# A change to a kernel

A Trainium2 kernel in Tile. Each change is traced through the code before it is run; then its result is given, and at the end why.

## The inputs

From the reference program:

~~~python
D_MODEL = 1024
BATCH = 1
SEQ = 1024
DEPTH = 1
CHUNK = 64
EPS = 1e-6
N_MOD = 6
D_HGRN = 512
D_S5 = 256
D_LRU = 256
D_MIX = D_HGRN + D_S5 + D_LRU
HGRN_HEADS = 4
HGRN_DK = D_HGRN // HGRN_HEADS
S5_GROUP = 16
S5_GROUPS = D_S5 // S5_GROUP
S5_STATE = 64
S5_DT_MIN = 0.001
S5_DT_MAX = 0.1
LRU_BLOCKS = 4
LRU_BLOCK = D_LRU // LRU_BLOCKS
CONV_W = 4
LRU_C = 8.0
PEER_HEADS = 8
N_KEYS = 128
N_EXPERTS = N_KEYS * N_KEYS
PEER_DQ = 256
PEER_TOPK = 16
PEER_BLOCK = 128
IN_COLS = 4 * D_HGRN + D_S5 + 2 * D_LRU
IN_SPLITS = (D_HGRN, 2 * D_HGRN, 3 * D_HGRN, 4 * D_HGRN, 4 * D_HGRN + D_S5, 4 * D_HGRN + D_S5 + D_LRU)
kernel_name = 'hybrid_hgrn2_s5_rglru_peer_adaln'
~~~

The reference program's inputs, by name, type and shape:

~~~text
x: float32 [1, 1024, 1024]
c: float32 [1, 1024]
w_mod: float32 [1, 1024, 6144]
b_mod: float32 [1, 6144]
g_mix: float32 [1, 1024]
w_in: float32 [1, 1024, 2816]
hgrn_lb_logits: float32 [1, 512]
s5_a_re: float32 [1, 16, 64]
s5_a_im: float32 [1, 16, 64]
s5_b_re: float32 [1, 16, 64, 16]
s5_b_im: float32 [1, 16, 64, 16]
s5_c_re: float32 [1, 16, 16, 64]
s5_c_im: float32 [1, 16, 16, 64]
s5_log_dt: float32 [1, 16]
s5_d: float32 [1, 256]
s5_w_glu: float32 [1, 256, 256]
s5_b_glu: float32 [1, 256]
lru_conv_w: float32 [1, 4, 256]
lru_conv_b: float32 [1, 256]
lru_w_a: float32 [1, 4, 64, 64]
lru_b_a: float32 [1, 256]
lru_w_x: float32 [1, 4, 64, 64]
lru_b_x: float32 [1, 256]
lru_lambda: float32 [1, 256]
g_branch: float32 [1, 1024]
w_out: float32 [1, 1024, 1024]
g_ffn: float32 [1, 1024]
peer_w_q: float32 [1, 1024, 2048]
peer_sub_keys: float32 [1, 2, 128, 128]
peer_u: float32 [1, 16384, 1024]
peer_v: float32 [1, 16384, 1024]
g_final: float32 [1024]
~~~

## The kernel

This version passes the check below.

~~~python
from contextlib import ExitStack
from itertools import chain
import math
import concourse.bass as bass
import concourse.tile as tile
from concourse import mybir
from concourse._compat import with_exitstack
from concourse.masks import make_identity
F32 = mybir.dt.float32
I32 = mybir.dt.int32
U32 = mybir.dt.uint32
U8 = mybir.dt.uint8
F32R = mybir.dt.float32r
AF = mybir.ActivationFunctionType
OP = mybir.AluOpType
AX = mybir.AxisListType
SEQ = 1024
DM = 1024
KT = DM // 128
EPS = 1e-6
BLOCKS = [1, 1, 2, 2, 2]
NTILE = SEQ // 128
DSET = [3, 4, 5]
ND = len(DSET) * 128
TBM = 256
GT = 16
GA = 8
AGB = 8
V_DVE = [5, 5, 8, 0, 0, 0, 8, 8]
PLAN = [("F", 0), ("P", 0, None), ("F", 1), ("F", 2), ("F", 3), ("F", 4), ("P", 1, 0), ("P", 2, 1), ("D",),
        ("P", 6, 2), ("P", 7, 6), ("P", None, 7), ("E",)]
NH = 4
HP = 8
TOPK = 16
NK = 128
CANDS = [(a, TOPK // (a + 1)) for a in range(TOPK)]
NCAND = sum(n for _, n in CANDS)
NEG = -3.0e38
COL_Q, COL_F, COL_I, COL_G, COL_U, COL_X, COL_Z = 0, 512, 1024, 1536, 2048, 2304, 2560
VECS = [("c", 8), ("b_mod", 48), ("g_mix", 8), ("g_branch", 8), ("g_ffn", 8), ("hgrn_lb_logits", 4),
        ("s5_d", 2), ("s5_b_glu", 2), ("lru_conv_b", 2), ("lru_b_a", 2), ("lru_b_x", 2),
        ("lru_lambda", 2), ("lru_conv_w", 8), ("s5_a_re", 8), ("s5_a_im", 8)]
@with_exitstack
def trunk(ctx, tc, x, c, w_mod, b_mod, g_mix, w_in, hgrn_lb_logits, s5_a_re, s5_a_im, s5_b_re, s5_b_im,
          s5_c_re, s5_c_im, s5_log_dt, s5_d, s5_w_glu, s5_b_glu, lru_conv_w, lru_conv_b,
          lru_w_a, lru_b_a, lru_w_x, lru_b_x, lru_lambda, g_branch, w_out, g_ffn,
          peer_w_q, peer_sub_keys, peer_u, peer_v, g_final, out):
    nc = tc.nc
    V, S, G, P_, D = nc.vector, nc.scalar, nc.gpsimd, nc.tensor, nc.sync
    src = {"c": c, "b_mod": b_mod, "g_mix": g_mix, "g_branch": g_branch, "g_ffn": g_ffn,
           "hgrn_lb_logits": hgrn_lb_logits, "s5_d": s5_d, "s5_b_glu": s5_b_glu, "lru_conv_b": lru_conv_b,
           "lru_b_a": lru_b_a, "lru_b_x": lru_b_x, "lru_lambda": lru_lambda, "lru_conv_w": lru_conv_w,
           "s5_a_re": s5_a_re, "s5_a_im": s5_a_im}
    x, w_mod, w_in, w_out, w_q = x[0], w_mod[0], w_in[0], w_out[0], peer_w_q[0]
    u_tab, v_tab, out = peer_u[0], peer_v[0], out[0]
    keep = ctx.enter_context(tc.tile_pool(name="keep", bufs=1))
    pk_ = ctx.enter_context(tc.tile_pool(name="pk", bufs=2))
    rp = ctx.enter_context(tc.tile_pool(name="rp", bufs=6))
    rctx, fctx = ExitStack(), ExitStack()
    sm = rctx.enter_context(tc.tile_pool(name="sm", bufs=2))
    ps = fctx.enter_context(tc.tile_pool(name="ps", bufs=4, space=bass.MemoryType.PSUM))
    ph = fctx.enter_context(tc.tile_pool(name="ph", bufs=2, space=bass.MemoryType.PSUM))
    pa = fctx.enter_context(tc.tile_pool(name="pa", bufs=1, space=bass.MemoryType.PSUM))
    const = fctx.enter_context(tc.tile_pool(name="const", bufs=1))
    wp = fctx.enter_context(tc.tile_pool(name="wp", bufs=3))
    xp = fctx.enter_context(tc.tile_pool(name="xp", bufs=2))
    hp_ = fctx.enter_context(tc.tile_pool(name="hp", bufs=2))
    pp = fctx.enter_context(tc.tile_pool(name="pp", bufs=1))
    t4 = fctx.enter_context(tc.tile_pool(name="t4", bufs=1))
    t2 = fctx.enter_context(tc.tile_pool(name="t2", bufs=3))
    sfp = fctx.enter_context(tc.tile_pool(name="sf", bufs=2))
    def bank():
        return ps.tile([128, 512], F32, name="bank")
    def T4():
        return t4.tile([128, 1024], F32, name="t4")
    def T2():
        return t2.tile([128, 512], F32, name="t2")
    def TS():
        return t2.tile([128, 512], F32, name="s5", bufs=5)
    def tile_n(pool, name, shape, n, **kw):
        return pool.tile([128] + shape[:-1] + [TBM], F32, name=name, **kw)[(slice(None),) * len(shape) + (slice(0, n),)]
    def mm(o, l, r, st, sp):
        P_.matmul(o, l, r, start=st, stop=sp)
    ident = keep.tile([128, 128], F32, name="ident")
    make_identity(nc, ident)
    ones = const.tile([128, 128], F32, name="ones")
    V.memset(ones, 1.0)
    epsc = keep.tile([128, 1], F32, name="epsc")
    V.memset(epsc, EPS)
    iof = keep.tile([128, 128], F32, name="iof")
    G.iota(iof, [[1, 128]], base=0, channel_multiplier=0, allow_small_or_imprecise_dtypes=True)
    rows = TS()[:, 0:128]
    V.memset(rows, 0.0)
    col = {}
    r0 = 0
    for nm, n in VECS:
        ap = src[nm]
        if nm == "lru_conv_w":
            ap = ap[0].rearrange("w (k p) -> (w k) p", p=128)
        elif nm in ("s5_a_re", "s5_a_im"):
            ap = ap[0].rearrange("(k two) s -> k (two s)", two=2)
        else:
            ap = ap.rearrange("o (k p) -> (o k) p", p=128)
        S.dma_start(out=rows[r0:r0 + n], in_=ap)
        col[nm] = r0
        r0 += n
    cols = const.tile([128, 128], F32, name="cols")
    b0 = bank()
    P_.transpose(b0[:, 0:128], rows, ident)
    V.tensor_copy(cols, b0[:, 0:128])
    def cv(nm, i=0, n=None):
        a = col[nm] + i
        return cols[:, a:a + (1 if n is None else n)]
    cond = const.tile([128, KT], F32, name="cond")
    S.activation(cond, cv("c", 0, 8), AF.Silu)
    mod = const.tile([128, 48], F32, name="mod")
    def load_w(w, c0):
        t = wp.tile([128, KT, 128], F32, name="w")
        D.dma_start(out=t, in_=w[:, c0:c0 + 128].rearrange("(k p) n -> p k n", p=128))
        return t
    def load_w2(w, k0, c0):
        t = wp.tile([128, 2, 512], F32, name="w")
        D.dma_start(out=t, in_=w[k0 * 128:(k0 + 2) * 128, c0:c0 + 512].rearrange("(k p) n -> p k n", p=128))
        return t
    def mod_rows(a):
        pm = bank()
        for k0 in range(0, KT, 2):
            w = load_w2(w_mod, k0, a * 128)
            for k in range(2):
                mm(pm, cond[:, k0 + k:k0 + k + 1].to_broadcast([128, 128]), w[:, k], k0 + k == 0, k0 + k == KT - 1)
        return pm
    def mod_cols(a):
        pm = mod_rows(a)
        for i in range(4):
            jk = TS()[:, 0:128]
            V.scalar_tensor_tensor(jk, pm[:, i * 128:i * 128 + 128], 1.0, ident, op0=OP.mult, op1=OP.mult,
                                   accum_out=mod[:, a + i:a + i + 1])
        V.tensor_tensor(mod[:, a:a + 4], mod[:, a:a + 4], cv("b_mod", a, 4), OP.add)
    for a in (0, 4, 8, 12):
        mod_cols(a)
    gmod = const.tile([128, KT], F32, name="gmod")
    V.scalar_tensor_tensor(gmod, mod[:, 8:16], 1.0, cv("g_mix", 0, 8), op0=OP.add, op1=OP.mult)
    def load_x(t):
        xt = xp.tile([128, DM], F32, name="xt")
        D.dma_start(out=xt, in_=x[t * 128:(t + 1) * 128])
        return xt
    def rstd_rows(ss, n, p=""):
        sm_ = pk_ if p else sfp
        r = sm_.tile([128, 1], F32, name=p + "rs")
        S.activation(r, ss, AF.Sqrt, bias=epsc, scale=1.0 / n)
        r2 = sm_.tile([128, 1], F32, name=p + "rs2")
        V.reciprocal(r2, r)
        return r2
    def rstd_newton(ss, n):
        nw = pk_.tile([128, 3], F32, name="nw")
        a, y, t = [nw[:, i:i + 1] for i in range(3)]
        V.tensor_scalar(a, ss, 1.0 / n, EPS, op0=OP.mult, op1=OP.add)
        V.tensor_single_scalar(t.bitcast(I32), a.bitcast(I32), 1, OP.arith_shift_right)
        V.tensor_scalar(y.bitcast(I32), t.bitcast(I32), -1.0, float(0x5F3759DF), op0=OP.mult, op1=OP.add)
        for _ in range(4):
            V.scalar_tensor_tensor(t, y, a, y, op0=OP.mult, op1=OP.mult)
            V.tensor_scalar(t, t, -0.5, 1.5, op0=OP.mult, op1=OP.add)
            V.tensor_tensor(y, y, t, OP.mult)
        return y
    def sumsq(xt, scr, p=""):
        ss = (pk_ if p else sfp).tile([128, 1], F32, name=p + "ss")
        S.activation(scr, xt, AF.Square, accum_out=ss)
        return ss
    it_ = t2.tile([128, 512], I32, name="s5", bufs=5)[:, 0:128]
    G.iota(it_, [[1, 128]], base=0, channel_multiplier=0)
    is_ = t2.tile([128, 512], I32, name="s5", bufs=5)[:, 0:128]
    G.iota(is_, [[0, 128]], base=0, channel_multiplier=1)
    xr_ = t2.tile([128, 512], I32, name="s5", bufs=5)[:, 0:128]
    V.tensor_tensor(xr_, it_, is_, OP.bitwise_xor)
    xf = TS()[:, 0:128]
    V.tensor_copy(xf, xr_)
    sf = TS()[:, 0:128]
    V.tensor_tensor(sf, it_, is_, OP.is_ge)
    xm = TS()[:, 0:128]
    V.scalar_tensor_tensor(xm, xf, 1.0, sf, op0=OP.add, op1=OP.mult)
    masks = const.tile([128, 8, 128], U8, name="masks")
    lo, hi = TS()[:, 0:128], None
    V.tensor_single_scalar(masks[:, 0], xm, 1.0, OP.is_equal)
    for m in range(7):
        b = 1 << m
        V.tensor_single_scalar(lo, xm, float(b + 1), OP.is_ge)
        V.scalar_tensor_tensor(masks[:, m + 1], xm, float(2 * b + 1), lo, op0=OP.is_lt, op1=OP.mult)
    lbt = const.tile([128, 4, 4], F32, name="lbt")
    lg = cv("hgrn_lb_logits", 0, 4)
    V.tensor_tensor(lbt[:, 0], lg, lg, OP.subtract)
    S.activation(lbt[:, 1], lbt[:, 0], AF.Exp)
    V.reciprocal(lbt[:, 2], lbt[:, 1])
    V.tensor_tensor(lbt[:, 3], lbt[:, 1], lbt[:, 2], OP.mult)
    lb = const.tile([128, 4], F32, name="lb")
    V.tensor_tensor(lb, lbt[:, 3], lbt[:, 3], OP.subtract)
    lb1 = const.tile([128, 4], F32, name="lb1")
    V.tensor_scalar(lb1, lb, -1.0, 1.0, op0=OP.mult, op1=OP.add)
    bd = const.tile([128, 4, 128], F32, name="bd")
    V.memset(bd, 0.0)
    for q in range(2):
        for e in range(2):
            S.dma_start(out=bd[64 * e:64 * e + 64, q, 64 * e:64 * e + 64], in_=lru_w_a[0, 2 * q + e])
            S.dma_start(out=bd[64 * e:64 * e + 64, 2 + q, 64 * e:64 * e + 64], in_=lru_w_x[0, 2 * q + e])
    sp = const.tile([128, 8, 2], F32, name="sp")
    lam = cv("lru_lambda", 0, 2)
    S.activation(sp[:, 0], lam, AF.Abs)
    S.activation(sp[:, 1], sp[:, 0], AF.Exp, scale=-1.0)
    V.tensor_scalar(sp[:, 2], sp[:, 1], 1.0, None, op0=OP.add)
    S.activation(sp[:, 3], sp[:, 2], AF.Ln)
    V.tensor_scalar(sp[:, 4], sp[:, 2], -1.0, 1e-30, op0=OP.add, op1=OP.max)
    V.reciprocal(sp[:, 5], sp[:, 4])
    V.tensor_tensor(sp[:, 5], sp[:, 5], sp[:, 3], OP.mult)
    V.tensor_tensor(sp[:, 5], sp[:, 5], sp[:, 1], OP.mult)
    V.tensor_single_scalar(sp[:, 6], sp[:, 2], 1.0, OP.is_equal)
    V.tensor_tensor(sp[:, 6], sp[:, 6], sp[:, 1], OP.mult)
    V.tensor_tensor(sp[:, 5], sp[:, 5], sp[:, 6], OP.add)
    V.tensor_scalar(sp[:, 7], lam, -1.0, 0.0, op0=OP.mult, op1=OP.max)
    V.tensor_tensor(sp[:, 7], sp[:, 7], sp[:, 5], OP.add)
    spp = const.tile([128, 2], F32, name="spp")
    spn = const.tile([128, 2], F32, name="spn")
    V.tensor_scalar(spp, sp[:, 7], 8.0, None, op0=OP.mult)
    V.tensor_scalar(spn, sp[:, 7], -8.0, None, op0=OP.mult)
    CW = [6.28125, 0.0019350051879882812, 3.0199159819567e-07]
    MAGIC = 12582912.0
    PI = 3.1415925
    def reduce_angle(a, n, tmp):
        V.tensor_scalar(tmp, a, 1.0 / (2.0 * math.pi), MAGIC, op0=OP.mult, op1=OP.add)
        V.tensor_scalar(tmp, tmp, MAGIC, None, op0=OP.subtract)
        for k in CW:
            V.scalar_tensor_tensor(a, tmp, -k, a, op0=OP.mult, op1=OP.add)
        V.tensor_scalar(a, a, PI, -PI, op0=OP.min, op1=OP.max)
    halfpi = const.tile([128, 1], F32, name="halfpi")
    V.memset(halfpi, math.pi / 2)
    def sincos(s_out, c_out, a, tmp):
        S.activation(s_out, a, AF.Sin)
        S.activation(tmp, a, AF.Abs)
        S.activation(c_out, tmp, AF.Sin, bias=halfpi, scale=-1.0)
    ld = const.tile([8, 2], F32, name="ld")
    S.dma_start(out=ld, in_=s5_log_dt.rearrange("o (k two) -> (o k) two", two=2))
    ldx = TS()[0:8, 0:128].rearrange("p (a b) -> p a b", a=2)
    V.tensor_copy(ldx, ld.unsqueeze(2).to_broadcast([8, 2, 64]))
    b1 = bank()
    P_.transpose(b1[:, 0:8], ldx.rearrange("k a b -> k (a b)"), ident[0:8, 0:8])
    z5 = const.tile([128, 16, 8], F32, name="z5")
    dtc, lre, lim, mag, th, sn, cs, tq, abr, abi, den, nr, zr_, zi_, ta, tb_ = [z5[:, i] for i in range(16)]
    S.activation(dtc, b1[:, 0:8], AF.Exp)
    V.tensor_single_scalar(lre, cv("s5_a_re", 0, 8), -1e-4, OP.min)
    V.tensor_copy(lim, cv("s5_a_im", 0, 8))
    V.tensor_tensor(mag, lre, dtc, OP.mult)
    S.activation(mag, mag, AF.Exp)
    V.tensor_tensor(th, lim, dtc, OP.mult)
    reduce_angle(th, 8, tq)
    sincos(sn, cs, th, tq)
    V.tensor_tensor(abr, mag, cs, OP.mult)
    V.tensor_tensor(abi, mag, sn, OP.mult)
    V.tensor_tensor(den, lre, lre, OP.mult)
    V.tensor_tensor(ta, lim, lim, OP.mult)
    V.tensor_tensor(den, den, ta, OP.add)
    V.reciprocal(den, den)
    V.tensor_scalar(nr, abr, 1.0, None, op0=OP.subtract)
    V.tensor_tensor(zr_, nr, lre, OP.mult)
    V.tensor_tensor(ta, abi, lim, OP.mult)
    V.tensor_tensor(zr_, zr_, ta, OP.add)
    V.tensor_tensor(zr_, zr_, den, OP.mult)
    V.tensor_tensor(zi_, abi, lre, OP.mult)
    V.tensor_tensor(ta, nr, lim, OP.mult)
    V.tensor_tensor(zi_, zi_, ta, OP.subtract)
    V.tensor_tensor(zi_, zi_, den, OP.mult)
    bre = TS()[:, 0:128].rearrange("p (k c) -> p k c", c=16)
    bim = TS()[:, 0:128].rearrange("p (k c) -> p k c", c=16)
    for t, a in ((bre, s5_b_re), (bim, s5_b_im)):
        S.dma_start(out=t, in_=a[0].rearrange("(k two) s c -> (two s) k c", two=2))
    bT = const.tile([128, 2, 8, 128], F32, name="bT")
    G.memset(bT, 0.0)
    zrb = zr_.unsqueeze(2).to_broadcast([128, 8, 16])
    zib = zi_.unsqueeze(2).to_broadcast([128, 8, 16])
    for ri in range(2):
        t1 = TS()[:, 0:128].rearrange("p (k c) -> p k c", c=16)
        t2_ = TS()[:, 0:128].rearrange("p (k c) -> p k c", c=16)
        V.tensor_tensor(t1, bre if ri == 0 else bim, zrb, OP.mult)
        V.tensor_tensor(t2_, bim if ri == 0 else bre, zib, OP.mult)
        bx = TS()[:, 0:256].rearrange("p (k e c) -> p k e c", e=2, c=16)
        V.memset(bx, 0.0)
        for e in range(2):
            pr = slice(64 * e, 64 * e + 64)
            V.tensor_tensor(bx[pr, :, e, :], t1[pr], t2_[pr], OP.subtract if ri == 0 else OP.add)
        bxf = bx.rearrange("p k e c -> p (k e c)")
        bb = bank()
        for q in range(2):
            P_.transpose(bb[:, q * 128:q * 128 + 128], bxf[:, q * 128:q * 128 + 128], ident)
        for k in range(8):
            pr = slice(32 * (k % 4), 32 * (k % 4) + 32)
            V.tensor_copy(bT[pr, ri, k], bb[pr, (k // 4) * 128:(k // 4) * 128 + 128])
    cT = const.tile([128, 2, 2, 128], F32, name="cT")
    for ri, a in ((0, s5_c_re), (1, s5_c_im)):
        cx = TS()[:, 0:256].rearrange("p (q e s) -> p q e s", q=2, e=2)
        V.memset(cx, 0.0)
        for g in range(16):
            S.dma_start(out=cx[16 * (g % 8):16 * (g % 8) + 16, g // 8, g % 2, :], in_=a[0, g])
        bb = bank()
        for q in range(2):
            P_.transpose(bb[:, q * 128:q * 128 + 128], cx[:, q].rearrange("p e s -> p (e s)"), ident)
        V.tensor_scalar(cT[:, ri], bb[:, 0:256].rearrange("p (q s) -> p q s", q=2),
                        1.0 if ri == 0 else -1.0, None, op0=OP.mult)
    tau = TS()[:, 0:128]
    G.iota(tau, [[1, 128]], base=1, channel_multiplier=0, allow_small_or_imprecise_dtypes=True)
    rotc = const.tile([128, 8, 128], F32, name="rotc")
    rots = const.tile([128, 8, 128], F32, name="rots")
    for half in range(2):
        angf, atf = TS(), TS()
        for k in range(4):
            kk = 4 * half + k
            V.tensor_scalar(angf[:, k * 128:k * 128 + 128], tau, th[:, kk:kk + 1], None, op0=OP.mult)
        reduce_angle(angf, 512, atf)
        kq = slice(4 * half, 4 * half + 4)
        sincos(rots[:, kq].rearrange("p k t -> p (k t)"), rotc[:, kq].rearrange("p k t -> p (k t)"), angf, atf)
    wglu = const.tile([128, 2, 256], F32, name="wglu")
    S.dma_start(out=wglu, in_=s5_w_glu[0].rearrange("(k p) n -> p k n", p=128))
    skT = const.tile([128, 2, 128], F32, name="skT")
    sk = TS()[:, 0:256].rearrange("p (a d) -> p a d", a=2)
    S.dma_start(out=sk, in_=peer_sub_keys[0].rearrange("a k d -> k a d"))
    bb = bank()
    for a in range(2):
        P_.transpose(bb[:, a * 128:a * 128 + 128], sk[:, a], ident)
    V.tensor_copy(skT, bb[:, 0:256].rearrange("p (a d) -> p a d", a=2))
    io50 = sm.tile([128, NCAND], F32, name="io50")
    G.iota(io50, [[1, NCAND]], base=0, channel_multiplier=0, allow_small_or_imprecise_dtypes=True)
    gfin = keep.tile([128, DM], F32, name="gfin")
    S.dma_start(out=gfin, in_=g_final.rearrange("(o d) -> o d", o=1).to_broadcast([128, DM]))
    state = const.tile([128, NH, 128], F32, name="state")
    V.memset(state, 0.0)
    s5s = const.tile([128, 2, 8], F32, name="s5s")
    V.memset(s5s, 0.0)
    xc_tail = const.tile([128, 2, 3], F32, name="xc_tail")
    V.memset(xc_tail, 0.0)
    lru_h = const.tile([128, 2], F32, name="lru_h")
    V.memset(lru_h, 0.0)
    bcast = {}
    x1d = tc.dram_tile([SEQ, DM], F32, name="x1d")
    h2r = tc.dram_tile([SEQ, DM], F32, name="h2r")
    h2d = tc.dram_tile([128, KT, ND], F32, name="h2d")
    gd = tc.dram_tile([ND // GT, 128, NK, GT], F32, name="gd")
    gff = const.tile([128, KT], F32, name="gff")
    def bc_row(nm, a):
        t = (keep if nm == "gt2" else const).tile([128, DM], F32, name=nm)
        for half in range(2):
            hs = slice(half * 512, half * 512 + 512)
            c0 = a * 128 + half * 512
            br = T2()
            D.dma_start(out=br, in_=b_mod[:, c0:c0 + 512].to_broadcast([128, 512]))
            V.tensor_tensor(t[:, hs], mod_rows(a + 4 * half), br, OP.add)
        bcast[nm] = t
    def late_mod():
        bc_row("gt1", 16)
        for a in (24, 28, 32, 36):
            mod_cols(a)
        V.scalar_tensor_tensor(gff, mod[:, 32:40], 1.0, cv("g_ffn", 0, 8), op0=OP.add, op1=OP.mult)
    def branch_norm(y, ks, n):
        TB = y[0].shape[-1]
        sq = [None] * len(ks)
        pb = bank()
        for i, k in enumerate(ks):
            s_ = t2.tile([128, TBM], F32, name="sq", bufs=1)[:, 0:TB]
            S.activation(s_, y[k], AF.Square)
            mm(pb[:, 0:TB], ones, s_, i == 0, i == len(ks) - 1)
        r = t2.tile([128, TBM], F32, name="rb", bufs=1)[:, 0:TB]
        S.activation(r, pb[:, 0:TB], AF.Sqrt, bias=epsc, scale=1.0 / n)
        V.reciprocal(r, r)
        for k in ks:
            V.scalar_tensor_tensor(y[k], y[k], cv("g_branch", k), r, op0=OP.mult, op1=OP.mult)
    def norm_T(xt, hT, j, sc_, sh_):
        xn = T4()
        r = rstd_rows(sumsq(xt, xn), DM)
        S.activation(xn, xt, AF.Copy, scale=r)
        for half in range(2):
            bk = bank()
            for k in range(4):
                kk = 4 * half + k
                P_.transpose(bk[:, k * 128:k * 128 + 128], xn[:, kk * 128:kk * 128 + 128], ident)
            for k in range(4):
                kk = 4 * half + k
                S.activation(hT[:, kk, j * 128:j * 128 + 128], bk[:, k * 128:k * 128 + 128], AF.Identity,
                             bias=sh_[:, kk:kk + 1], scale=sc_[:, kk:kk + 1])
    def front(t0, xts):
        NT = len(xts)
        TB = 128 * NT
        hT = tile_n(hp_, "hT", [KT, TB], TB)
        for j in range(NT):
            norm_T(xts[j], hT, j, gmod, mod[:, 0:8])
        def proj(c0):
            w = load_w(w_in, c0)
            bk = bank()
            for k in range(KT):
                mm(bk[:, 0:TB], w[:, k], hT[:, k], k == 0, k == KT - 1)
            return bk[:, 0:TB]
        f = tile_n(pp, "f", [NH, TB], TB)
        q = tile_n(pp, "q", [NH, TB], TB)
        kk_ = tile_n(pp, "kk_", [NH, TB], TB)
        v = pp.tile([128, TBM // 128, 512], F32, name="v")
        u = tile_n(pp, "u", [2, TB], TB)
        xc = pp.tile([128, 2, TBM + 3], F32, name="xc")[:, :, 0:TB + 3]
        zg = tile_n(pp, "zg", [2, TB], TB)
        for h in range(NH):
            S.activation(f[:, h], proj(COL_F + 128 * h), AF.Sigmoid)
        for h in range(NH):
            S.activation(f[:, h], f[:, h], AF.Identity, bias=lb[:, h:h + 1], scale=lb1[:, h:h + 1])
        S.activation(kk_, f, AF.Identity, bias=ones[:, 0:1], scale=-1.0)
        for h in range(NH):
            S.activation(q[:, h], proj(COL_Q + 128 * h), AF.Silu)
        vb = [bank() for _ in range(NT)]
        for k0 in range(0, KT, 2):
            w = load_w2(w_in, k0, COL_I)
            for j in range(NT):
                for k in range(2):
                    mm(vb[j], hT[:, k0 + k, j * 128:j * 128 + 128], w[:, k], k0 + k == 0, k0 + k == KT - 1)
        for j in range(NT):
            S.copy(v[:, j], vb[j])
        V.tensor_copy(xc[:, :, 0:3], xc_tail)
        for i in range(2):
            S.copy(u[:, i], proj(COL_U + 128 * i))
        for i in range(2):
            S.copy(xc[:, i, 3:], proj(COL_X + 128 * i))
        V.tensor_copy(xc_tail, xc[:, :, TB:TB + 3])
        for i in range(2):
            S.activation(zg[:, i], proj(COL_Z + 128 * i), AF.Gelu_apprx_tanh)
        E_ = G if t0 > 0 else V
        def s5_parts():
            ys = tile_n(t2, "ys", [2, TB], TB, bufs=1)
            for cc in range(NT):
                cs_ = slice(cc * 128, cc * 128 + 128)
                for qg in range(2):
                    yield
                    kq = slice(4 * qg, 4 * qg + 4)
                    wr, wi, zr, zi, t_ = [t2.tile([128, 4, 128], F32, name="s5", bufs=5) for _ in range(5)]
                    pb = [bank().rearrange("p (k t) -> p k t", k=4) for _ in range(2)]
                    for j in range(4):
                        for ri in range(2):
                            mm(pb[ri][:, j], bT[:, ri, 4 * qg + j], u[:, qg, cs_], True, True)
                    V.tensor_tensor(wr, pb[0], rotc[:, kq], OP.mult)
                    V.tensor_tensor(t_, pb[1], rots[:, kq], OP.mult)
                    V.tensor_tensor(wr, wr, t_, OP.add)
                    V.tensor_tensor(wi, pb[1], rotc[:, kq], OP.mult)
                    V.tensor_tensor(t_, pb[0], rots[:, kq], OP.mult)
                    V.tensor_tensor(wi, wi, t_, OP.subtract)
                    for k in range(4):
                        kk = 4 * qg + k
                        for ri, (zz, ww) in enumerate(((zr, wr), (zi, wi))):
                            V.tensor_tensor_scan(zz[:, k], mag[:, kk:kk + 1].to_broadcast([128, 128]), ww[:, k],
                                                 s5s[:, ri, kk:kk + 1], OP.mult, OP.add)
                    E_.tensor_tensor(wr, zr, rotc[:, kq], OP.mult)
                    E_.tensor_tensor(t_, zi, rots[:, kq], OP.mult)
                    E_.tensor_tensor(wr, wr, t_, OP.subtract)
                    E_.tensor_tensor(wi, zr, rots[:, kq], OP.mult)
                    E_.tensor_tensor(t_, zi, rotc[:, kq], OP.mult)
                    E_.tensor_tensor(wi, wi, t_, OP.add)
                    V.tensor_copy(s5s[:, 0, kq], wr[:, :, 127])
                    V.tensor_copy(s5s[:, 1, kq], wi[:, :, 127])
                    py = bank()
                    for j in range(4):
                        js = slice(32 * j, 32 * j + 32)
                        mm(py[js, 0:128], cT[:, 0, qg, js], wr[:, j], True, False)
                        mm(py[js, 0:128], cT[:, 1, qg, js], wi[:, j], False, True)
                    V.scalar_tensor_tensor(ys[:, qg, cs_], u[:, qg, cs_], cv("s5_d", qg), py[:, 0:128],
                                           op0=OP.mult, op1=OP.add)
            yield
            S.activation(ys, ys, AF.Gelu_apprx_tanh)
            for qo in range(2):
                pg = bank()
                for qi in range(2):
                    mm(pg[:, 0:TB], wglu[:, qi, qo * 128:qo * 128 + 128], ys[:, qi], qi == 0, qi == 1)
                S.activation(u[:, qo], pg[:, 0:TB], AF.Sigmoid, bias=cv("s5_b_glu", qo))
            V.tensor_tensor(u, u, ys, OP.mult)
        def lru_parts():
            xv = tile_n(t2, "lr", [2, TB], TB, bufs=4)
            ga = tile_n(t2, "lr", [2, TB], TB, bufs=4)
            gi = tile_n(t2, "lr", [2, TB], TB, bufs=4)
            aw = tile_n(t2, "lr", [2, TB], TB, bufs=4)
            for i in range(2):
                V.tensor_scalar(xv[:, i], xc[:, i, 0:TB], cv("lru_conv_w", i), cv("lru_conv_b", i),
                                op0=OP.mult, op1=OP.add)
                for w in range(1, 4):
                    V.scalar_tensor_tensor(xv[:, i], xc[:, i, w:w + TB], cv("lru_conv_w", 2 * w + i), xv[:, i],
                                           op0=OP.mult, op1=OP.add)
            yield
            for i in range(2):
                pg = bank()
                mm(pg[:, 0:TB], bd[:, i], xv[:, i], True, True)
                mm(pg[:, TB:2 * TB], bd[:, 2 + i], xv[:, i], True, True)
                S.activation(ga[:, i], pg[:, 0:TB], AF.Sigmoid, bias=cv("lru_b_a", i))
                S.activation(gi[:, i], pg[:, TB:2 * TB], AF.Sigmoid, bias=cv("lru_b_x", i))
            for i in range(2):
                S.activation(aw[:, i], ga[:, i], AF.Tanh, scale=spp[:, i:i + 1])
                S.activation(ga[:, i], ga[:, i], AF.Exp, scale=spn[:, i:i + 1])
            yield
            V.tensor_tensor(gi, gi, xv, OP.mult)
            V.tensor_scalar(xv, aw, 1.0, None, op0=OP.add)
            V.reciprocal(xv, xv)
            V.tensor_tensor(aw, aw, xv, OP.mult)
            S.activation(aw, aw, AF.Sqrt, scale=2.0)
            V.tensor_tensor(gi, gi, aw, OP.mult)
            for i in range(2):
                V.tensor_tensor_scan(xv[:, i], ga[:, i], gi[:, i], lru_h[:, i:i + 1], OP.mult, OP.add)
                V.tensor_copy(lru_h[:, i:i + 1], xv[:, i, TB - 1:TB])
            V.tensor_tensor(zg, xv, zg, OP.mult)
            yield
        yh = f
        cks = [slice(cc * 128, cc * 128 + 128) for cc in range(NT)]
        scT = []
        for cc in range(NT):
            sc_ = t2.tile([128, NH, 128], F32, name="scT", bufs=2)
            G.memset(sc_, 0.0)
            scT.append(sc_)
        def level(m):
            for cc in range(NT):
                pk = ph.tile([128, NH, 128], F32, name="pk")
                for h in range(NH):
                    mm(pk[:, h], kk_[:, h, cks[cc]], q[:, h, cks[cc]], True, True)
                V.copy_predicated(scT[cc], masks[:, m].unsqueeze(1).to_broadcast([128, NH, 128]), pk)
        parts = chain(lru_parts(), s5_parts())
        level(0)
        next(parts, None)
        V.tensor_tensor(q, q, f, OP.mult)
        pr = f
        for m in range(7):
            level(m + 1)
            next(parts, None)
            bs = 1 << m
            n = TB // (2 * bs)
            qv = q.rearrange("p h (n e b) -> p h n e b", e=2, b=bs)[:, :, :, 1]
            kv = kk_.rearrange("p h (n e b) -> p h n e b", e=2, b=bs)[:, :, :, 0]
            prv = pr.rearrange("p h (n e) -> p h n e", e=2)
            prn = sfp.tile([128, NH, TBM // (2 * bs)], F32, name=f"pr{m}", bufs=1)[:, :, 0:n]
            if bs == 1:
                qv, kv = qv[:, :, :, 0], kv[:, :, :, 0]
                V.tensor_tensor(qv, qv, prv[:, :, :, 0], OP.mult)
                V.tensor_tensor(kv, kv, prv[:, :, :, 1], OP.mult)
            else:
                V.tensor_tensor(qv, qv, prv[:, :, :, 0].unsqueeze(3).to_broadcast([128, NH, n, bs]), OP.mult)
                V.tensor_tensor(kv, kv, prv[:, :, :, 1].unsqueeze(3).to_broadcast([128, NH, n, bs]), OP.mult)
            V.tensor_tensor(prn, prv[:, :, :, 0], prv[:, :, :, 1], OP.mult)
            pr = prn
        for cc in range(NT):
            cs_ = cks[cc]
            po = bank()
            for h in range(NH):
                hs = slice(h * 128, h * 128 + 128)
                mm(po[:, hs], v[:, cc, hs], scT[cc][:, h], True, False)
                mm(po[:, hs], state[:, h], q[:, h, cs_], False, True)
            pt = bank()
            for h in range(NH):
                P_.transpose(pt[:, h * 128:h * 128 + 128], kk_[:, h, cs_], ident)
            kt = T2()
            S.copy(kt, pt)
            pst = bank()
            for h in range(NH):
                hs = slice(h * 128, h * 128 + 128)
                mm(pst[:, hs], kt[:, hs], v[:, cc, hs], True, True)
            for h in range(NH):
                V.scalar_tensor_tensor(state[:, h], state[:, h], pr[:, h, cc:cc + 1], pst[:, h * 128:h * 128 + 128],
                                       op0=OP.mult, op1=OP.add)
            sq = T2()
            S.activation(sq, po, AF.Square)
            o_ = T2()
            S.copy(o_, po)
            pn = bank()
            mm(pn, ones, sq, True, True)
            rn = T2()
            S.activation(rn, pn, AF.Sqrt, bias=epsc, scale=1.0 / 128)
            V.reciprocal(rn, rn)
            V.tensor_tensor(yh[:, :, cs_], o_.rearrange("p (h t) -> p h t", h=NH),
                            rn.rearrange("p (h t) -> p h t", h=NH), OP.mult)
        for _ in parts:
            pass
        g = tile_n(pp, "q", [NH, TB], TB)
        for h in range(NH):
            S.activation(g[:, h], proj(COL_G + 128 * h), AF.Silu)
        V.tensor_tensor(yh, yh, g, OP.mult)
        y = [yh[:, h] for h in range(NH)] + [u[:, i] for i in range(2)] + [zg[:, i] for i in range(2)]
        if t0 == 0:
            late_mod()
        branch_norm(y, [0, 1, 2, 3], 512)
        branch_norm(y, [4, 5], 256)
        branch_norm(y, [6, 7], 256)
        for half in range(2):
            po = [bank() for _ in range(NT)]
            for k0 in range(0, KT, 2):
                w = load_w2(w_out, k0, half * 512)
                for j in range(NT):
                    for k in range(2):
                        mm(po[j], y[k0 + k][:, j * 128:j * 128 + 128], w[:, k], k0 + k == 0, k0 + k == KT - 1)
            hs = slice(half * 512, half * 512 + 512)
            for j in range(NT):
                t = T2()
                V.tensor_tensor(t, po[j], bcast["gt1"][:, hs], OP.mult)
                V.tensor_tensor(xts[j][:, hs], xts[j][:, hs], t, OP.add)
        h2s = []
        h2T = tile_n(hp_, "hT", [KT, TB], TB)
        for j in range(NT):
            D.dma_start(out=x1d[(t0 + j) * 128:(t0 + j + 1) * 128], in_=xts[j])
            norm_T(xts[j], h2T, j, gff, mod[:, 24:32])
            if t0 + j in DSET:
                tk = DSET.index(t0 + j) * 128
                D.dma_start(out=h2d[:, :, tk:tk + 128], in_=h2T[:, :, j * 128:j * 128 + 128])
                h2s.append(None)
                continue
            h2 = T4()
            for half in range(2):
                bk = bank()
                for k in range(4):
                    kk = 4 * half + k
                    P_.transpose(bk[:, k * 128:k * 128 + 128], h2T[:, kk, j * 128:j * 128 + 128], ident)
                S.copy(h2[:, half * 512:half * 512 + 512], bk)
            D.dma_start(out=h2r[(t0 + j) * 128:(t0 + j + 1) * 128], in_=h2)
            h2s.append(None)
        vals = [sm.tile([128, 16, TOPK], F32, name="vals", bufs=2) for _ in range(NT)]
        inds = [sm.tile([128, 16, TOPK], U32, name="inds", bufs=2) for _ in range(NT)]
        for hpi in range(2 * HP):
            w = load_w(w_q, hpi * 128)
            bk = bank()
            for k in range(KT):
                mm(bk[:, 0:TB], w[:, k], h2T[:, k], k == 0, k == KT - 1)
            qT = t2.tile([128, TBM], F32, name="qT", bufs=2)[:, 0:TB]
            S.copy(qT, bk[:, 0:TB])
            bs = bank()
            for j in range(NT):
                mm(bs[:, j * 128:j * 128 + 128], qT[:, j * 128:j * 128 + 128], skT[:, hpi % 2], True, True)
            sc = t2.tile([128, TBM], F32, name="sc", bufs=2)[:, 0:TB]
            S.copy(sc, bs[:, 0:TB])
            for j in range(NT):
                sj = sc[:, j * 128:j * 128 + 128]
                top16(vals[j][:, hpi], inds[j][:, hpi], sj, 128)
        res = []
        for j in range(NT):
            res.append(route(vals[j], inds[j], E_))
        return h2s, res
    def top16(vo, io, s_, n):
        rest = sm.tile([128, n], F32, name=f"rest{n}")
        V.max(vo[:, 0:8], s_)
        V.max_index(io[:, 0:8], vo[:, 0:8], s_)
        V.match_replace(rest, vo[:, 0:8], s_, NEG)
        V.max(vo[:, 8:16], rest)
        V.max_index(io[:, 8:16], vo[:, 8:16], rest)
    def route(vals, inds, E_):
        vv = vals.rearrange("p (h e) k -> p h e k", e=2)
        fi = sm.tile([128, 16, TOPK], F32, name="fi", bufs=1)
        V.tensor_copy(fi, inds)
        fv = fi.rearrange("p (h e) k -> p h e k", e=2)
        V.tensor_scalar(fv[:, :, 0], fv[:, :, 0], float(NK), None, op0=OP.mult)
        cand = sm.tile([128, HP, NCAND], F32, name="cand", bufs=1)
        cidx = sm.tile([128, HP, NCAND], F32, name="cidx", bufs=1)
        o = 0
        for a, n in CANDS:
            if n > 1:
                for dst, s_ in ((cand, vv), (cidx, fv)):
                    V.tensor_tensor(dst[:, :, o:o + n], s_[:, :, 1, 0:n],
                                    s_[:, :, 0, a:a + 1].to_broadcast([128, HP, n]), OP.add)
                o += n
        m = NCAND - o
        for dst, s_ in ((cand, vv), (cidx, fv)):
            V.tensor_tensor(dst[:, :, o:], s_[:, :, 0, TOPK - m:], s_[:, :, 1, 0:1].to_broadcast([128, HP, m]), OP.add)
        best = sm.tile([128, HP, TOPK], F32, name="best", bufs=1)
        pos = sm.tile([128, HP, TOPK], U32, name="pos", bufs=1)
        for h in range(HP):
            top16(best[:, h], pos[:, h], cand[:, h], NCAND)
        pf = sm.tile([128, HP, TOPK], F32, name="pf", bufs=1)
        V.tensor_copy(pf, pos)
        ef = sm.tile([128, HP, TOPK], F32, name="ef", bufs=1)
        for h in range(HP):
            oh = sm.tile([128, TOPK, NCAND], F32, name="oh", bufs=1)
            V.tensor_tensor(oh, io50.unsqueeze(1).to_broadcast([128, TOPK, NCAND]),
                            pf[:, h].unsqueeze(2).to_broadcast([128, TOPK, NCAND]), OP.is_equal)
            E_.tensor_tensor(oh, oh, cidx[:, h].unsqueeze(1).to_broadcast([128, TOPK, NCAND]), OP.mult)
            V.tensor_reduce(ef[:, h], oh, AX.X, OP.add)
        eid = pk_.tile([128, HP * TOPK], I32, name="eid", bufs=NTILE - 1)
        V.tensor_copy(eid, ef.rearrange("p h k -> p (h k)"))
        gate = pk_.tile([128, HP, TOPK], F32, name="gate", bufs=NTILE - 1)
        V.tensor_tensor(gate, best, best[:, :, 0:1].to_broadcast([128, HP, TOPK]), OP.subtract)
        S.activation(gate, gate, AF.Exp)
        gs = sm.tile([128, HP], F32, name="gs")
        V.tensor_reduce(gs, gate, AX.X, OP.add)
        V.reciprocal(gs, gs)
        V.tensor_tensor(gate, gate, gs.unsqueeze(2).to_broadcast([128, HP, TOPK]), OP.mult)
        return eid, gate
    NS = HP * TOPK
    class Tok:
        pass
    def u_start(t, h2, eid, gate):
        o = Tok()
        o.t, o.h2, o.eid, o.gate = t, h2, eid, gate
        o.act = pk_.tile([128, NS], F32, name="act", bufs=3)
        if t not in DSET:
            o.h2 = pk_.tile([128, DM], F32, name="h2", bufs=2)
            S.dma_start(out=o.h2, in_=h2r[t * 128:(t + 1) * 128])
        return o
    def gates(j, dp, gps):
        _, _, eid, gate = toks[DSET[j]]
        ti = dp.tile([128, 2, NS], I32, name="ti", bufs=1)
        V.tensor_single_scalar(ti[:, 0], eid, 7, OP.arith_shift_right)
        V.tensor_single_scalar(ti[:, 1], eid, 127, OP.bitwise_and)
        tf = dp.tile([128, 2, NS], F32, name="tf", bufs=1)
        V.tensor_copy(tf, ti)
        bk = gps.tile([128, 4, 128], F32, name="gk")
        P_.transpose(bk[:, 0], tf[:, 0], ident)
        P_.transpose(bk[:, 1], tf[:, 1], ident)
        P_.transpose(bk[:, 2], gate.rearrange("p h k -> p (h k)"), ident)
        tT = dp.tile([128, 3, NS], F32, name="tT")
        S.copy(tT[:, 0], bk[:, 0])
        S.copy(tT[:, 1], bk[:, 1])
        S.copy(tT[:, 2], bk[:, 2])
        for c in range(128 // GT):
            stg = dp.tile([128, NK, GT], F32, name="stg")
            for q in range(GT // 4):
                pg = gps.tile([128, 4, 128], F32, name="gk")
                for i in range(4):
                    t = c * GT + q * 4 + i
                    ts = slice(t, t + 1)
                    o2 = dp.tile([128, 128], F32, name="o2", bufs=3)
                    V.tensor_scalar(o2, iof, tT[:, 1, ts], None, op0=OP.is_equal)
                    o1 = dp.tile([128, 128], F32, name="o1", bufs=3)
                    V.tensor_scalar(o1, iof, tT[:, 0, ts], tT[:, 2, ts], op0=OP.is_equal, op1=OP.mult)
                    mm(pg[:, i], o2, o1, True, True)
                S.copy(stg[:, :, q * 4:q * 4 + 4].rearrange("p a t -> p t a"), pg)
            D.dma_start(out=gd[j * (128 // GT) + c], in_=stg)
    def dense():
        fctx.close()
        rctx.close()
        dv = ctx.enter_context(tc.tile_pool(name="dv", bufs=2))
        nt = len(DSET)
        dk = ctx.enter_context(tc.tile_pool(name="dk", bufs=1))
        dp = ctx.enter_context(tc.tile_pool(name="dp", bufs=2))
        dps = ctx.enter_context(tc.tile_pool(name="dps", bufs=1, space=bass.MemoryType.PSUM))
        with tc.tile_pool(name="gps", bufs=4, space=bass.MemoryType.PSUM) as gps:
            for j in range(nt):
                gates(j, dp, gps)
        pd = ctx.enter_context(tc.tile_pool(name="pd", bufs=1, space=bass.MemoryType.PSUM))
        acc = [pd.tile([128, DM], F32, name=f"acc{j}") for j in range(nt)]
        hh = dk.tile([128, KT, ND], F32R, name="hh")
        hl = dk.tile([128, KT, ND], F32R, name="hl")
        for k in range(KT):
            hr = dp.tile([128, ND], F32, name="ag", bufs=AGB)
            D.dma_start(out=hr, in_=h2d[:, k])
            S.copy(hh[:, k], hr)
            V.tensor_tensor(hl[:, k], hr, hh[:, k].bitcast(F32), OP.subtract)
        for g in range(NK):
            rs_ = slice(g * 128, g * 128 + 128)
            un = dp.tile([128, DM], F32, name="un", bufs=3)
            D.dma_start(out=un, in_=u_tab[rs_])
            vn = dv.tile([128, DM], F32, name="vn", bufs=3)
            D.dma_start(out=vn, in_=v_tab[rs_])
            if g % GA == 0:
                gt = dp.tile([128, ND // GT, GA, GT], F32, name="gt")
                D.dma_start(out=gt, in_=gd[:, :, g:g + GA].rearrange("c p a t -> p c a t"))
            uh = dp.tile([128, KT, 128], F32R, name="uh")
            ul = dp.tile([128, KT, 128], F32R, name="ul")
            for half in range(2):
                ks = slice(4 * half, 4 * half + 4)
                bk = dps.tile([128, 4, 128], F32, name="T")
                for k in range(4):
                    kk = 4 * half + k
                    P_.transpose(bk[:, k], un[:, kk * 128:kk * 128 + 128], ident)
                S.copy(uh[:, ks], bk)
                V.tensor_tensor(ul[:, ks], bk, uh[:, ks].bitcast(F32), OP.subtract)
            pA = dps.tile([128, 512], F32, name="A")[:, 0:ND]
            for k in range(KT):
                mm(pA, uh[:, k], hh[:, k], k == 0, False)
                mm(pA, ul[:, k], hh[:, k], False, False)
                mm(pA, uh[:, k], hl[:, k], False, k == KT - 1)
            ag = dp.tile([128, ND], F32, name="ag", bufs=AGB)
            S.activation(ag, pA, AF.Gelu_apprx_tanh)
            agv = ag.rearrange("p (c t) -> p c t", t=GT)
            V.tensor_tensor(agv, agv, gt[:, :, g % GA], OP.mult)
            wh = dp.tile([128, ND], F32R, name="wh")
            S.copy(wh, ag)
            wl = dp.tile([128, ND], F32R, name="wl")
            V.tensor_tensor(wl, ag, wh.bitcast(F32), OP.subtract)
            vh = dv.tile([128, DM], F32R, name="vh")
            S.copy(vh, vn)
            vl = dv.tile([128, DM], F32R, name="vl")
            G.tensor_tensor(vl, vn, vh.bitcast(F32), OP.subtract)
            for j in range(nt):
                js = slice(j * 128, j * 128 + 128)
                for half in range(2):
                    hs = slice(half * 512, half * 512 + 512)
                    mm(acc[j][:, hs], wh[:, js], vh[:, hs], g == 0, False)
                    mm(acc[j][:, hs], wh[:, js], vl[:, hs], False, False)
                    mm(acc[j][:, hs], wl[:, js], vh[:, hs], False, g == NK - 1)
        dense.end = acc, dp, dv
    def dense_end():
        acc, dp, dv = dense.end
        for j in range(len(DSET)):
            tmp = dp.tile([128, DM], F32, name="un", bufs=3)
            V.tensor_tensor(tmp, acc[j], bcast["gt2"], OP.mult)
            finish(DSET[j], tmp, dv.tile([128, DM], F32, name="vn", bufs=3))
    def u_slot(o, k):
        ur = rp.tile([128, DM], F32, name="row")
        G.indirect_dma_start(out=ur, out_offset=None, in_=u_tab,
                             in_offset=bass.IndirectOffsetOnAxis(ap=o.eid[:, k:k + 1], axis=0))
        V.scalar_tensor_tensor(ur, ur, 1.0, o.h2, op0=OP.mult, op1=OP.mult, accum_out=o.act[:, k:k + 1])
    def v_start(o):
        o.wgt = pk_.tile([128, NS], F32, name="wgt")
        S.activation(o.wgt, o.act, AF.Gelu_apprx_tanh)
        V.tensor_tensor(o.wgt, o.wgt, o.gate.rearrange("p h k -> p (h k)"), OP.mult)
        o.acc = pa.tile([128, DM], F32, name="acc") if V_DVE[o.t] < 8 else None
        o.fin = pk_.tile([128, DM], F32, name="fin", bufs=1)
        on_dve = lambda k: k % 8 < V_DVE[o.t]
        o.dv = on_dve
        o.on_pe = [k for k in range(NS) if not on_dve(k)]
        o.on_dve = [k for k in range(NS) if on_dve(k)]
    def v_slot(o, k):
        vr = rp.tile([128, DM], F32, name="row")
        G.indirect_dma_start(out=vr, out_offset=None, in_=v_tab,
                             in_offset=bass.IndirectOffsetOnAxis(ap=o.eid[:, k:k + 1], axis=0))
        if o.dv(k):
            if k == o.on_dve[0]:
                V.tensor_scalar(o.fin, vr, o.wgt[:, k:k + 1], None, op0=OP.mult)
            else:
                V.scalar_tensor_tensor(o.fin, vr, o.wgt[:, k:k + 1], o.fin, op0=OP.mult, op1=OP.add)
            return
        dg = pk_.tile([128, 128], F32, name="dg", bufs=3)
        S.activation(dg, ident, AF.Copy, scale=o.wgt[:, k:k + 1])
        for half in range(2):
            hs = slice(half * 512, half * 512 + 512)
            mm(o.acc[:, hs], dg, vr[:, hs], k == o.on_pe[0], k == o.on_pe[-1])
    def v_end(o):
        t, tmp = o.t, o.fin
        if o.acc is not None:
            V.tensor_tensor(tmp, tmp, o.acc, OP.add)
        V.tensor_tensor(tmp, tmp, bcast["gt2"], OP.mult)
        finish(t, tmp, rp.tile([128, DM], F32, name="row"))
    def finish(t, tmp, xt):
        S.dma_start(out=xt, in_=x1d[t * 128:(t + 1) * 128])
        V.tensor_tensor(tmp, tmp, xt, OP.add)
        r = rstd_newton(sumsq(tmp, xt, "f"), DM)
        V.scalar_tensor_tensor(tmp, tmp, r, gfin, op0=OP.mult, op1=OP.mult)
        S.dma_start(out=out[t * 128:(t + 1) * 128], in_=tmp)
    blocks, t0 = [], 0
    for n in BLOCKS:
        blocks.append((t0, n))
        t0 += n
    toks = {}
    def run_front(b):
        t0, n = blocks[b]
        xts = [load_x(t0 + j) for j in range(n)]
        h2s, res = front(t0, xts)
        for j in range(n):
            toks[t0 + j] = (t0 + j, h2s[j], *res[j])
        if b == 0:
            bc_row("gt2", 40)
    def phase(tu, tv):
        o = v = None
        if tu is not None:
            o = toks[tu] = u_start(*toks[tu])
        if tv is not None:
            v = toks[tv]
            v_start(v)
        for k in range(NS):
            if o is not None:
                u_slot(o, k)
            if v is not None:
                v_slot(v, k)
        if v is not None:
            v_end(v)
    for step in PLAN:
        if step[0] == "F":
            run_front(step[1])
        elif step[0] == "D":
            dense()
        elif step[0] == "E":
            dense_end()
        else:
            phase(step[1], step[2])
_INS = ['x', 'c', 'w_mod', 'b_mod', 'g_mix', 'w_in', 'hgrn_lb_logits', 's5_a_re', 's5_a_im', 's5_b_re', 's5_b_im',
        's5_c_re', 's5_c_im', 's5_log_dt', 's5_d', 's5_w_glu', 's5_b_glu', 'lru_conv_w', 'lru_conv_b',
        'lru_w_a', 'lru_b_a', 'lru_w_x', 'lru_b_x', 'lru_lambda', 'g_branch', 'w_out', 'g_ffn',
        'peer_w_q', 'peer_sub_keys', 'peer_u', 'peer_v', 'g_final']
_OUTS = [((1, 1024, 1024), 'float32')]
def kernel(**inputs):
    import numpy as _np
    import concourse.bacc as _bacc
    import concourse.tile as _tile
    from concourse import mybir as _mybir
    from concourse.bass_utils import run_bass_kernel_spmd as _run
    nc = _bacc.Bacc("TRN2", target_bir_lowering=False, num_devices=1)
    arrays, args = {}, []
    for name in _INS:
        a = _np.ascontiguousarray(inputs[name])
        arrays[f"in_{name}_dram"] = a
        args.append(nc.dram_tensor(f"in_{name}_dram", a.shape, _mybir.dt.from_np(a.dtype), kind="ExternalInput").ap())
    for i, (shape, dtype) in enumerate(_OUTS):
        dt = _mybir.dt.from_np(_np.dtype(dtype))
        args.append(nc.dram_tensor(f"out_{i}_dram", shape, dt, kind="ExternalOutput").ap())
    with _tile.TileContext(nc, schedule_with_timeline_sim=True) as tc:
        trunk(tc, *args)
    r = _run(nc, [arrays], core_ids=[0])
    got = tuple(r.results[0][f"out_{i}_dram"] for i in range(len(_OUTS)))
    return got[0]
~~~

## The check

Each version is built for the chip and then run in the instruction-level simulator with its race detector on. The run must end, and the outputs must be finite and agree with the reference within bounds. A version can fail by a data race, a semaphore race, a deadlock, NaN or inf, wrong values, a read of memory that it has not written, or a refusal by the build. The simulator fills memory that was never written with NaN and refuses most reads of bytes that still belong to an earlier tile. Tile gives a tile its slot at its first write; tiles of one tag take their slots in the order in which the code first writes them, while other ready work may be reordered; a deadlock over slots is found when the kernel is built. The race detector takes semaphore waits and drains, with what follows from them, as order. Queue order serves between TensorE's matmuls and transposes, except in the row-tile case below; on another engine it does not order a compute instruction's write after an earlier compute instruction's read, whatever the distance. It also counts as data races, when nothing orders them, two engines on one PSUM bank and 32-partition quadrant, reads included; two matmuls from different row tiles of one tiling mode into one bank and quadrant; and two Pool instructions in which different Q7 cores both read or both write the same 16 partitions, the cores being counted from each operand's start partition. A wait on an engine's compute instruction covers its earlier compute instructions. Most reads of SBUF or PSUM bytes last written under another tensor's name are refused, padding included.

## Change 1, to the kernel above

~~~diff
--- before.py
+++ after.py
@@ -25,9 +25,11 @@
 TBM = 256
 GT = 16
 GA = 8
-AGB = 8
+AGB = 4
+RB = 5
+EB = 6
 V_DVE = [5, 5, 8, 0, 0, 0, 8, 8]
-PLAN = [("F", 0), ("P", 0, None), ("F", 1), ("F", 2), ("F", 3), ("F", 4), ("P", 1, 0), ("P", 2, 1), ("D",),
+PLAN = [("F", 0), ("P", 0, None), ("F", 1), ("F", 2), ("F", 3), ("G", 0), ("F", 4), ("G", 1), ("G", 2), ("P", 1, 0), ("P", 2, 1), ("D",),
         ("P", 6, 2), ("P", 7, 6), ("P", None, 7), ("E",)]
 NH = 4
 HP = 8
@@ -55,7 +57,7 @@
     u_tab, v_tab, out = peer_u[0], peer_v[0], out[0]
     keep = ctx.enter_context(tc.tile_pool(name="keep", bufs=1))
     pk_ = ctx.enter_context(tc.tile_pool(name="pk", bufs=2))
-    rp = ctx.enter_context(tc.tile_pool(name="rp", bufs=6))
+    rp = ctx.enter_context(tc.tile_pool(name="rp", bufs=RB))
     rctx, fctx = ExitStack(), ExitStack()
     sm = rctx.enter_context(tc.tile_pool(name="sm", bufs=2))
     ps = fctx.enter_context(tc.tile_pool(name="ps", bufs=4, space=bass.MemoryType.PSUM))
@@ -68,6 +70,7 @@
     pp = fctx.enter_context(tc.tile_pool(name="pp", bufs=1))
     t4 = fctx.enter_context(tc.tile_pool(name="t4", bufs=1))
     t2 = fctx.enter_context(tc.tile_pool(name="t2", bufs=3))
+    gp = fctx.enter_context(tc.tile_pool(name="gp", bufs=1))
     sfp = fctx.enter_context(tc.tile_pool(name="sf", bufs=2))
     def bank():
         return ps.tile([128, 512], F32, name="bank")
@@ -671,9 +674,9 @@
                             pf[:, h].unsqueeze(2).to_broadcast([128, TOPK, NCAND]), OP.is_equal)
             E_.tensor_tensor(oh, oh, cidx[:, h].unsqueeze(1).to_broadcast([128, TOPK, NCAND]), OP.mult)
             V.tensor_reduce(ef[:, h], oh, AX.X, OP.add)
-        eid = pk_.tile([128, HP * TOPK], I32, name="eid", bufs=NTILE - 1)
+        eid = pk_.tile([128, HP * TOPK], I32, name="eid", bufs=EB)
         V.tensor_copy(eid, ef.rearrange("p h k -> p (h k)"))
-        gate = pk_.tile([128, HP, TOPK], F32, name="gate", bufs=NTILE - 1)
+        gate = pk_.tile([128, HP, TOPK], F32, name="gate", bufs=EB)
         V.tensor_tensor(gate, best, best[:, :, 0:1].to_broadcast([128, HP, TOPK]), OP.subtract)
         S.activation(gate, gate, AF.Exp)
         gs = sm.tile([128, HP], F32, name="gs")
@@ -689,34 +692,35 @@
         o.t, o.h2, o.eid, o.gate = t, h2, eid, gate
         o.act = pk_.tile([128, NS], F32, name="act", bufs=3)
         if t not in DSET:
-            o.h2 = pk_.tile([128, DM], F32, name="h2", bufs=2)
+            o.h2 = pk_.tile([128, DM], F32, name="h2", bufs=1)
             S.dma_start(out=o.h2, in_=h2r[t * 128:(t + 1) * 128])
         return o
-    def gates(j, dp, gps):
+    def gates(j):
         _, _, eid, gate = toks[DSET[j]]
-        ti = dp.tile([128, 2, NS], I32, name="ti", bufs=1)
+        ti = sm.tile([128, TOPK * NCAND], I32, name="oh", bufs=1)[:, 0:2 * NS].rearrange("p (a s) -> p a s", a=2)
         V.tensor_single_scalar(ti[:, 0], eid, 7, OP.arith_shift_right)
         V.tensor_single_scalar(ti[:, 1], eid, 127, OP.bitwise_and)
-        tf = dp.tile([128, 2, NS], F32, name="tf", bufs=1)
+        tf = sm.tile([128, TOPK * NCAND], F32, name="oh", bufs=1)[:, 0:2 * NS].rearrange("p (a s) -> p a s", a=2)
         V.tensor_copy(tf, ti)
-        bk = gps.tile([128, 4, 128], F32, name="gk")
+        bk = bank().rearrange("p (i t) -> p i t", i=4)
         P_.transpose(bk[:, 0], tf[:, 0], ident)
         P_.transpose(bk[:, 1], tf[:, 1], ident)
         P_.transpose(bk[:, 2], gate.rearrange("p h k -> p (h k)"), ident)
-        tT = dp.tile([128, 3, NS], F32, name="tT")
+        tT = gp.tile([128, 3, NS], F32, name="tT", bufs=1)
         S.copy(tT[:, 0], bk[:, 0])
-        S.copy(tT[:, 1], bk[:, 1])
+        S.activation(tT[:, 1], bk[:, 1], AF.Copy, scale=-1.0)
         S.copy(tT[:, 2], bk[:, 2])
         for c in range(128 // GT):
-            stg = dp.tile([128, NK, GT], F32, name="stg")
+            stg = gp.tile([128, NK, GT], F32, name="stg", bufs=1)
             for q in range(GT // 4):
-                pg = gps.tile([128, 4, 128], F32, name="gk")
+                pg = bank().rearrange("p (i t) -> p i t", i=4)
                 for i in range(4):
                     t = c * GT + q * 4 + i
                     ts = slice(t, t + 1)
-                    o2 = dp.tile([128, 128], F32, name="o2", bufs=3)
-                    V.tensor_scalar(o2, iof, tT[:, 1, ts], None, op0=OP.is_equal)
-                    o1 = dp.tile([128, 128], F32, name="o1", bufs=3)
+                    o2 = gp.tile([128, 128], F32, name="o2", bufs=2)
+                    S.activation(o2, iof, AF.Abs, bias=tT[:, 1, ts])
+                    S.activation(o2, o2, AF.Relu, bias=ones[:, 0:1], scale=-1.0)
+                    o1 = gp.tile([128, 128], F32, name="o1", bufs=2)
                     V.tensor_scalar(o1, iof, tT[:, 0, ts], tT[:, 2, ts], op0=OP.is_equal, op1=OP.mult)
                     mm(pg[:, i], o2, o1, True, True)
                 S.copy(stg[:, :, q * 4:q * 4 + 4].rearrange("p a t -> p t a"), pg)
@@ -729,9 +733,6 @@
         dk = ctx.enter_context(tc.tile_pool(name="dk", bufs=1))
         dp = ctx.enter_context(tc.tile_pool(name="dp", bufs=2))
         dps = ctx.enter_context(tc.tile_pool(name="dps", bufs=1, space=bass.MemoryType.PSUM))
-        with tc.tile_pool(name="gps", bufs=4, space=bass.MemoryType.PSUM) as gps:
-            for j in range(nt):
-                gates(j, dp, gps)
         pd = ctx.enter_context(tc.tile_pool(name="pd", bufs=1, space=bass.MemoryType.PSUM))
         acc = [pd.tile([128, DM], F32, name=f"acc{j}") for j in range(nt)]
         hh = dk.tile([128, KT, ND], F32R, name="hh")
@@ -816,7 +817,7 @@
             else:
                 V.scalar_tensor_tensor(o.fin, vr, o.wgt[:, k:k + 1], o.fin, op0=OP.mult, op1=OP.add)
             return
-        dg = pk_.tile([128, 128], F32, name="dg", bufs=3)
+        dg = pk_.tile([128, 128], F32, name="dg", bufs=2)
         S.activation(dg, ident, AF.Copy, scale=o.wgt[:, k:k + 1])
         for half in range(2):
             hs = slice(half * 512, half * 512 + 512)
@@ -865,6 +866,8 @@
             run_front(step[1])
         elif step[0] == "D":
             dense()
+        elif step[0] == "G":
+            gates(step[1])
         elif step[0] == "E":
             dense_end()
         else:
~~~

### Trace

1. The diff in order.
   - Constants: `AGB` 8→4 (tag `ag` in `dp`), new `RB = 5` (tag `row`) and `EB = 6` (tags `eid`, `gate`).
   - `PLAN` gains `("G", 0)` before F4, and `("G", 1)`, `("G", 2)` after it. Pool `rp` takes `bufs=RB`.
   - New pool `gp`, bufs=1, in `fctx`.
   - `eid`, `gate`: 7→6 slots. `h2`: 2→1 slots.
   - `gates`: `ti` and `tf` move from `dp` to pool `sm` under `name="oh", bufs=1`. `bk` and `pg` move to `bank()`. `tT`, `stg`, `o2`, `o1` move to `gp`. `tT[:, 1]` is negated. The `o2` one-hot moves from VectorE to ScalarE, as Abs then Relu.
   - `dense` loses the `gps` pool and the calls to `gates`. `dg`: 3→2 slots. The step dispatcher gains `"G"`.

2. `AGB = 4`. The `hr` loop writes `ag` eight times; each tile is read by `S.copy(hh[:, k], hr)` and the subtract, then released. The main loop makes one `ag` per g, read by `wh`, `wl` and the multiply. At most one or two are needed together, so four slots close it. `row` with 5 slots: `u_slot` and `v_slot` each finish with their row inside their own iteration, and `v_end` takes one. No hold on more than two at once; closed.

3. `EB = 6`. The tiles of `eid` come in order t0 to t7. Before F4, t0..t5 fill the six slots. Is a slot free for t6? t0 is still wanted by `v_slot` in P(1, 0), t1 in P(1, 0) and P(2, 1), t2 in P(2, 1) and P(6, 2). t3 is in `DSET` and is read only by `gates(0)`, which is ahead of F4, so t6 can take its slot. t7 wants a second one: t4 is read last in `gates(1)`, t5 in `gates(2)`, both written after F4. Work may be reordered, so the question is whether `gates(1)` depends on the `eid` of t7. Its inputs are t4's `eid` and `gate`; its `oh` tiles come after t7's eight `oh` tiles, which feed `ef` and do not need t7's `eid`. Its banks follow F4's last bank, also independent of it. So t7 alone makes no cycle, provided `gates(1)` itself can proceed.

4. `gates(0)`, first lines, by slots of tag `oh` in `sm`:
   `ti = sm.tile([128, TOPK * NCAND], I32, name="oh", bufs=1)[:, 0:2 * NS]...`
   `tf = sm.tile([128, TOPK * NCAND], F32, name="oh", bufs=1)[:, 0:2 * NS]...`
   `V.tensor_copy(tf, ti)`
   `NCAND` = 16+8+5+4+3+2+2+2+8 = 50, so both tiles are 800 × 4 = 3200 bytes, the same size as route's `oh`; 2·NS = 256 elements fit. Does the name decide the slot? The passing code draws `it_` (I32) and `TS()` (F32) from `t2` under `name="s5", bufs=5`, and `g` shares `q`'s single `pp` slot by name. The name is the tag, and the dtype does not separate tags. The pool default of 2 is overridden by `bufs=1`.

5. The walk through that one slot.
   - The last `oh` of F3's route for t5 is released after `V.tensor_reduce(ef[:, h], oh, AX.X, OP.add)`.
   - `V.tensor_single_scalar(ti[:, 0], eid, 7, ...)` is `ti`'s first write: `ti` takes slot 0. The second write fills `ti[:, 1]`.
   - `V.tensor_copy(tf, ti)` is `tf`'s first write, so `tf` needs a slot before the copy issues. The only slot belongs to `ti`.
   - `ti` is released when all its accessors are done. The copy is one of them, as its source.

   So the copy waits for the release of `ti`, and that release waits for the copy. Can reordering break this? No: the cycle lies in one instruction with its own source and destination, whatever else is ready. Route's own `oh` has no such pair, since each is reduced into `ef` before the next. In the old `gates`, `ti` and `tf` had separate tags in `dp`. The cycle is closed and is met on the first `gates` call, before F4's `oh` tiles can be written.

6. Space, since a refusal there might be met first. Front-phase bytes per partition, each tile rounded up to 32:
   - `keep` 9248; `pk` 18048 (`eid` 3072, `gate` 3072, `act` 1536, `h2` 4096, `wgt` 1024, `fin` 4096, `dg` 1024, small 128); `rp` 20480; `sm` 15552.
   - `const` 32992; `wp` 12288; `xp` 8192; `hp` 16384; `pp` 22560; `t4` 4096; `t2` 36864.
   - `gp` 1536 + 8192 + 1024 + 1024 = 11776; `sf` 4256.

   The total is 212736. The Trainium skill's SBUF page gives 224 KiB active less 16 KiB scratch, about 208 KiB = 212992. It fits, but only narrowly, on this count. The dense phase shrinks: `dp` loses the gate tiles and four `ag` slots.

7. PSUM. Front: `ps` 4 + `ph` 2 + `pa` 2 (a [128, 1024] F32 tile is 4 KiB) = 8 banks, unchanged. Dense: `T` and `A` 2 + `acc` 3 × 2 = 8. Closed. `bk[:, 3]` is never read, so no unwritten bank columns are touched.

8. The ScalarE one-hot. `tT[:, 1]` holds minus the key; Abs(iof − key) is 0 at the key and at least 1 elsewhere; Relu(1 − that) gives 1 or 0 exactly, for integers up to 127. The `[128, 1]` biases are in SBUF, and `ones` is in `const`, open until `dense` closes `fctx`. The operands are legal.

9. The remaining points. `gd` is written by all three `gates` calls before `dense` reads it, and Tile tracks the tensor. `gates` unpacks `toks[3..5]`, still tuples because `phase` never takes a `DSET` tile as `tu`. `h2` with one slot: in the overlaps tu is the only reader of `h2`, so each is released at the end of its u phase. `dg` with two slots is read by its two matmuls and released. All close.

10. Ranking. The self-cycle over tag `oh` at `V.tensor_copy(tf, ti)` is certain on any schedule and appears while the kernel is being built. The narrow space margin is a lesser risk, because the sum stays under the limit. No value fault or race was found in the rest. The forecast is a slot deadlock, found by the build in the first `gates` call.

Verdict before the run: it deadlocks (chance of passing: 3 in 100).

### Result

The version deadlocked.

~~~text
DeadlockException: Deadlock detected!
Tile t4_7801 (needed by I-7803, InstActivation from kernel.py::170) is waiting for a slot of tag 't4' (without tag= or offset=, a tile's tag is its name) of pool 't4' (bufs=1); all of that tag's slots are held by t4_7775.
Tile w_7870 (needed by I-7871, InstDMACopy from kernel.py::122) is waiting for a slot of tag 'w' (without tag= or offset=, a tile's tag is its name) of pool 'wp' (bufs=3); all of that tag's slots are held by w_7834, w_7846, w_7858.
Tile oh_6912 (needed by I-6913, InstTensorCopy from kernel.py::704) is waiting for a slot of tag 'oh' (without tag= or offset=, a tile's tag is its name) of pool 'sm' (bufs=1); all of that tag's slots are held by oh_6909.
If the tiles on a line above must be live at the same time, raise bufs= for their tag or give some of them another tag.
  line 895, in kernel: with _tile.TileContext(nc, schedule_with_timeline_sim=True) as tc:
~~~

## Trying a fix

Step 5 of the trace found this fault: `oh_6909` is `ti`, holding the only `oh` slot of `sm`, and `oh_6912` is `tf`, waiting at I-6913, the `tensor_copy`. The `t4` and `w` lines are likely front work queued behind it. One tile must hold both halves.

~~~diff
--- before.py
+++ after.py
@@ -698,8 +698,9 @@
     def gates(j):
         _, _, eid, gate = toks[DSET[j]]
-        ti = sm.tile([128, TOPK * NCAND], I32, name="oh", bufs=1)[:, 0:2 * NS].rearrange("p (a s) -> p a s", a=2)
+        tif = sm.tile([128, TOPK * NCAND], F32, name="oh", bufs=1)
+        ti = tif[:, 0:2 * NS].bitcast(I32).rearrange("p (a s) -> p a s", a=2)
         V.tensor_single_scalar(ti[:, 0], eid, 7, OP.arith_shift_right)
         V.tensor_single_scalar(ti[:, 1], eid, 127, OP.bitwise_and)
-        tf = sm.tile([128, TOPK * NCAND], F32, name="oh", bufs=1)[:, 0:2 * NS].rearrange("p (a s) -> p a s", a=2)
+        tf = tif[:, 2 * NS:4 * NS].rearrange("p (a s) -> p a s", a=2)
         V.tensor_copy(tf, ti)
         bk = bank().rearrange("p (i t) -> p i t", i=4)
~~~

Each `gates` call now takes one `oh` slot, so the copy waits for no release. Its halves cover elements 0 to 255 and 256 to 511 of 800, and the front total stays at 212736 bytes. The risks are that narrow margin and a second slot cycle around `eid` of t7 with `EB = 6`; its wait for `gates(1)` appears acyclic. Chance of passing: 82 in 100.

The patched version passed the check.

The run confirms that the slot cycle is gone and that no second fault showed in the simulator; the patched version was not run on a chip. It is a cure and gives up no part of the change. The cause's "One tile must hold both halves" is too strong: another single-slot tag would do for `tf`, such as `fi` of `sm`, whose 16 · 16 = 256 elements are exactly enough.

## Why change 1 failed

Under Tile a tile takes its slot at its first write and gives it back after its last use. An instruction that makes the first write of one tile while reading another of the same single-slot tag therefore waits for itself.

In the kernel before the change, `ti` and `tf` had different names in `dp`, hence different tags and separate slots, so the copy never waited for its own source.

On a chip. The build stops while the instructions are being ordered, so no program exists and nothing reaches a chip.

The trace in hindsight. Steps 4 and 5 decided it, and they hold. The patched version keeps the pools, sizes and ScalarE one-hot, so its pass settles the doubts over space and over `EB = 6`, `RB = 5` and `AGB = 4` for the build and simulator.

To carry over. When scratch tiles are moved under an existing tag, count the tiles of that tag that must be live at once against its slots. If the tiles that hold all the slots cannot be released until a later tile of the tag has been written, that later tile's first write waits forever; with one slot, a single instruction that reads one tile and makes the first write of the next is enough.
